# Low halves of the feed-forward weight split moved from the vector engine to a ScalarE negation plus accumulating DMAs on the GpSimd queue

A Trainium2 kernel in raw Bass, reviewed for correctness before it was run.

## The reference

~~~python
import math
import jax, jax.numpy as jnp
from jax import lax
import numpy as np
D_MODEL = 1024
BATCH = 1
SEQ = 1024
DEPTH = 2
DEC_BATCH = 1
DEC_SEQ = 64
PAST_LEN = 512
CHUNK = 64
WIDTH_A = 512
WIDTH_B = 512
MIX_WIDTH = WIDTH_A + WIDTH_B
SSM_GROUP_CH = 16
SSM_GROUPS = WIDTH_A // SSM_GROUP_CH
SSM_STATE = 64
POOL_WINDOWS = (2, 4, 8, 16)
POOL_GROUPS = len(POOL_WINDOWS)
POOL_GROUP_CH = WIDTH_B // POOL_GROUPS
POOL_HIST = max(POOL_WINDOWS) - 1
D_FF = 4 * D_MODEL
RMS_EPS = 1e-5
DT_MIN = 1e-3
DT_MAX = 1e-1
kernel_name = "s5_pool_hybrid_stream_step"
def rmsnorm(x, g):
    xf = x.astype(jnp.float32)
    y = xf * lax.rsqrt(jnp.mean(xf * xf, axis=-1, keepdims=True) + RMS_EPS)
    return (y * g.astype(jnp.float32)).astype(x.dtype)
def _scan_op(e1, e2):
    a1, b1 = e1
    a2, b2 = e2
    return a1 * a2, a2 * b1 + b2
def s5_mixer(u, h0, lam_re, lam_im, log_dt, b_re, b_im, c_re, c_im, d, w_glu):
    bsz, L, _ = u.shape
    f32 = jnp.float32
    lam = lax.complex(lam_re.astype(f32), lam_im.astype(f32))
    dt = jnp.exp(log_dt.astype(f32))[:, None]
    lam_dt = lam * dt
    lam_bar = jnp.exp(lam_dt)
    b = lax.complex(b_re.astype(f32), b_im.astype(f32))
    b_bar = ((lam_bar - 1.0) / lam)[..., None] * b
    c = lax.complex(c_re.astype(f32), c_im.astype(f32))
    blk = min(L, CHUNK)
    nblk = L // blk
    ug = u.astype(f32).reshape(bsz, nblk, blk, SSM_GROUPS, SSM_GROUP_CH).transpose(1, 0, 2, 3, 4)
    lam_pow = jnp.exp(lam_dt[None] * jnp.arange(1, blk + 1, dtype=f32)[:, None, None])
    a_elems = jnp.broadcast_to(lam_bar, (bsz, blk, SSM_GROUPS, SSM_STATE))
    def step(h, u_blk):
        bu = jnp.einsum('btgc,gpc->btgp', u_blk.astype(jnp.complex64), b_bar)
        _, hs = lax.associative_scan(_scan_op, (a_elems, bu), axis=1)
        hs = hs + lam_pow[None] * h[:, None]
        y = jnp.einsum('gcp,btgp->btgc', c, hs).real
        return hs[:, -1], y
    h_last, ys = lax.scan(step, h0, ug)
    y = ys.transpose(1, 0, 2, 3, 4).reshape(bsz, L, WIDTH_A)
    y = y + d.astype(f32) * u.astype(f32)
    z = jax.nn.gelu(y)
    out = z * jax.nn.sigmoid(z @ w_glu.astype(f32))
    return out.astype(u.dtype), h_last
def pool_mixer(u, hist, start_pos, w_pool, scale):
    bsz, L, _ = u.shape
    full = jnp.concatenate([hist.astype(u.dtype), u], axis=1)
    ff = full.astype(jnp.float32)
    cs0 = jnp.concatenate([jnp.zeros((bsz, 1, WIDTH_B), jnp.float32), lax.cumsum(ff, axis=1)], axis=1)
    pos = jnp.arange(L) + start_pos
    groups = []
    for k, w in enumerate(POOL_WINDOWS):
        sl = slice(k * POOL_GROUP_CH, (k + 1) * POOL_GROUP_CH)
        wsum = cs0[:, POOL_HIST + 1:POOL_HIST + 1 + L, sl] - cs0[:, POOL_HIST + 1 - w:POOL_HIST + 1 - w + L, sl]
        cnt = jnp.minimum(pos + 1, w).astype(jnp.float32)[None, :, None]
        groups.append(wsum / cnt)
    pooled = jnp.stack(groups, axis=2)
    diff = pooled - u.astype(jnp.float32).reshape(bsz, L, POOL_GROUPS, POOL_GROUP_CH)
    y = jnp.einsum('blkc,kcd->blkd', diff, w_pool.astype(jnp.float32)).reshape(bsz, L, WIDTH_B)
    y = y * scale.astype(jnp.float32)
    new_hist = full[:, -POOL_HIST:]
    return y.astype(u.dtype), new_hist
def trunk_layer(x, h0, pool_hist, start_pos, g_mix, g_ffn, w_in, lam_re, lam_im, log_dt,
                b_re, b_im, c_re, c_im, d, w_glu, w_pool, pool_scale, w_out, w_ff1, w_ff2):
    hn = rmsnorm(x, g_mix)
    proj = hn @ w_in
    u_a = proj[..., :WIDTH_A]
    u_b = proj[..., WIDTH_A:]
    y_a, h_last = s5_mixer(u_a, h0, lam_re, lam_im, log_dt, b_re, b_im, c_re, c_im, d, w_glu)
    y_b, new_hist = pool_mixer(u_b, pool_hist, start_pos, w_pool, pool_scale)
    x = x + jnp.concatenate([y_a, y_b], axis=-1) @ w_out
    hf = rmsnorm(x, g_ffn)
    x = x + jnp.square(jax.nn.relu(hf @ w_ff1)) @ w_ff2
    return x, h_last, new_hist
def setup_inputs(seed: int = 0) -> dict:
    key = jax.random.key(seed)
    ks = jax.random.split(key, 24)
    f32 = jnp.float32
    nrm = lambda k, s, sc: jax.random.normal(k, s, f32) * sc
    n_idx = jnp.arange(SSM_STATE, dtype=f32)
    lam_re = -0.5 + 0.01 * jax.random.normal(ks[5], (DEPTH, SSM_GROUPS, SSM_STATE), f32)
    lam_im = math.pi * n_idx[None, None, :] + 0.01 * jax.random.normal(ks[6], (DEPTH, SSM_GROUPS, SSM_STATE), f32)
    log_dt = jax.random.uniform(ks[7], (DEPTH, SSM_GROUPS), f32, math.log(DT_MIN), math.log(DT_MAX))
    return {
        "x_prompt": nrm(ks[0], (BATCH, SEQ, D_MODEL), 1.0),
        "x_sample": nrm(ks[1], (DEC_BATCH, DEC_SEQ, D_MODEL), 1.0),
        "state_ssm_re": nrm(ks[2], (DEPTH, DEC_BATCH, SSM_GROUPS, SSM_STATE), 0.1),
        "state_ssm_im": nrm(ks[3], (DEPTH, DEC_BATCH, SSM_GROUPS, SSM_STATE), 0.1),
        "state_pool": nrm(ks[4], (DEPTH, DEC_BATCH, POOL_HIST, WIDTH_B), 1.0),
        "g_mix": 1.0 + nrm(ks[8], (DEPTH, D_MODEL), 0.02),
        "g_ffn": 1.0 + nrm(ks[9], (DEPTH, D_MODEL), 0.02),
        "w_in": nrm(ks[10], (DEPTH, D_MODEL, MIX_WIDTH), D_MODEL ** -0.5),
        "ssm_lambda_re": lam_re,
        "ssm_lambda_im": lam_im,
        "ssm_log_dt": log_dt,
        "ssm_b_re": nrm(ks[11], (DEPTH, SSM_GROUPS, SSM_STATE, SSM_GROUP_CH), (2 * SSM_GROUP_CH) ** -0.5),
        "ssm_b_im": nrm(ks[12], (DEPTH, SSM_GROUPS, SSM_STATE, SSM_GROUP_CH), (2 * SSM_GROUP_CH) ** -0.5),
        "ssm_c_re": nrm(ks[13], (DEPTH, SSM_GROUPS, SSM_GROUP_CH, SSM_STATE), (2 * SSM_STATE) ** -0.5),
        "ssm_c_im": nrm(ks[14], (DEPTH, SSM_GROUPS, SSM_GROUP_CH, SSM_STATE), (2 * SSM_STATE) ** -0.5),
        "ssm_d": nrm(ks[15], (DEPTH, WIDTH_A), 1.0),
        "w_glu": nrm(ks[16], (DEPTH, WIDTH_A, WIDTH_A), WIDTH_A ** -0.5),
        "w_pool": nrm(ks[17], (DEPTH, POOL_GROUPS, POOL_GROUP_CH, POOL_GROUP_CH), POOL_GROUP_CH ** -0.5),
        "pool_scale": 1.0 + nrm(ks[18], (DEPTH, WIDTH_B), 0.05),
        "w_out": nrm(ks[19], (DEPTH, MIX_WIDTH, D_MODEL), MIX_WIDTH ** -0.5),
        "w_ff1": nrm(ks[20], (DEPTH, D_MODEL, D_FF), D_MODEL ** -0.5),
        "w_ff2": nrm(ks[21], (DEPTH, D_FF, D_MODEL), D_FF ** -0.5),
        "g_final": 1.0 + nrm(ks[22], (D_MODEL,), 0.02),
    }
def reference(x_prompt, x_sample, state_ssm_re, state_ssm_im, state_pool, g_mix, g_ffn, w_in,
              ssm_lambda_re, ssm_lambda_im, ssm_log_dt, ssm_b_re, ssm_b_im, ssm_c_re, ssm_c_im,
              ssm_d, w_glu, w_pool, pool_scale, w_out, w_ff1, w_ff2, g_final):
    f32 = jnp.float32
    xp = x_prompt
    xs = x_sample
    p_re, p_im, p_pool, s_re, s_im, s_pool = [], [], [], [], [], []
    for l in range(DEPTH):
        lw = (g_mix[l], g_ffn[l], w_in[l], ssm_lambda_re[l], ssm_lambda_im[l], ssm_log_dt[l],
              ssm_b_re[l], ssm_b_im[l], ssm_c_re[l], ssm_c_im[l], ssm_d[l], w_glu[l], w_pool[l],
              pool_scale[l], w_out[l], w_ff1[l], w_ff2[l])
        h0_p = jnp.zeros((xp.shape[0], SSM_GROUPS, SSM_STATE), jnp.complex64)
        hist_p = jnp.zeros((xp.shape[0], POOL_HIST, WIDTH_B), xp.dtype)
        xp, hp_last, hist_p_new = trunk_layer(xp, h0_p, hist_p, 0, *lw)
        p_re.append(hp_last.real)
        p_im.append(hp_last.imag)
        p_pool.append(hist_p_new)
        h0_s = lax.complex(state_ssm_re[l].astype(f32), state_ssm_im[l].astype(f32))
        xs, hs_last, hist_s_new = trunk_layer(xs, h0_s, state_pool[l], PAST_LEN, *lw)
        s_re.append(hs_last.real)
        s_im.append(hs_last.imag)
        s_pool.append(hist_s_new)
    y_prompt = rmsnorm(xp, g_final)
    y_sample = rmsnorm(xs, g_final)
    new_p_ssm_re = jnp.stack(p_re, axis=0)
    new_p_ssm_im = jnp.stack(p_im, axis=0)
    new_p_pool = jnp.stack(p_pool, axis=0)
    new_s_ssm_re = jnp.stack(s_re, axis=0)
    new_s_ssm_im = jnp.stack(s_im, axis=0)
    new_s_pool = jnp.stack(s_pool, axis=0)
    return (y_prompt, y_sample, new_p_ssm_re, new_p_ssm_im, new_p_pool, new_s_ssm_re, new_s_ssm_im, new_s_pool)
_drawn_inputs = setup_inputs
def setup_inputs(seed=0):
    import zlib
    import numpy as np
    out = dict(_drawn_inputs(seed))
    spreads = {}
    factors = {'ssm_lambda_re': 3.14, 'ssm_c_re': 3.127, 'ssm_c_im': 3.169, 'g_final': 2.815}
    for name, (base, spread) in spreads.items():
        noise = np.random.default_rng([zlib.crc32(name.encode()), seed]).standard_normal(out[name].shape)
        drawn = base * np.exp(spread * noise) if base else spread * noise
        out[name] = __import__('jax').numpy.asarray(drawn.astype(out[name].dtype))
    for name, factor in factors.items():
        out[name] = (out[name] * factor).astype(out[name].dtype)
    return out
~~~

## The kernel before

This version passed the check below.

Parts that the change does not touch are left out, as marked.

~~~python
from contextlib import ExitStack
import numpy as np
import concourse.bass as bass
from concourse import mybir
F32 = mybir.dt.float32
F32R = mybir.dt.float32r
ALU = mybir.AluOpType
ACT = mybir.ActivationFunctionType
P = 128
DM = 1024
LAYERS = 2
SEQ, DSEQ = 1024, 64
BLK = 8
JP, JS = SEQ // BLK, DSEQ // BLK
J = JP + JS
JW = J + 1
T = BLK * J
TB = -(-T // 128)
KD = DM // P
KA = 4
DFF = 4 * DM
GROUPS, CH, ST = 32, 16, 64
GP = GROUPS // 2
EPS = 1e-5
CHUNKS = ((0, 3), (3, 6), (6, 8))
WIDE = 3 * J
B_WIN, B_WOB, B_GLU, B_WOA, B_FF = 0, 8, 12, 14, 18
FFC = DFF // P // KD
NC = 2 * FFC
NB = B_FF + 2 * KD * FFC
T_WIN, T_WOB, T_GLU, T_WOA, T_FF = 0, 8, 16, 20, 28
NT = T_FF + NC * (KA + KD)
NM = 17
C_LRE, C_LIM, C_LDT = 0, 16, 32
C_M = 48
C_BRE = C_M + NM * GP
C_BIM, C_CRE, C_CIM = C_BRE + 256, C_BRE + 512, C_BRE + 768
C_ID = C_BRE + 1024
C_HIST = C_ID + 128
C_RC = C_HIST + 64
NPP = C_RC + 64
L_FFN, L_NEXT, L_SCALE, NLP = 0, 8, 16, 20
D_D, D_INIT, ND = 0, 32, 64
TWO_PI = 6.283185307179586
# ... lines 45 to 47 left out
MAGIC = 12582912.0
KERNEL_AFTER = {3: 0, 4: 1, 6: 2, 7: 3}
def small_numbers():
    order = []
    def sums(phase):
        order.extend(("sum", phase, c) for c in range(3))
    def turns(l, q):
# ... lines 55 to 89 left out
def hybrid_trunk(nc, x_in, w_blocks, w_pool, prep_in, gain0, layer_in, dstate_in,
                 y_out, pool_out, ssm_out):
    x_hist = nc.dram_tensor("x_kept", (KD, P, T), F32, kind="Internal").ap()
    ua_dram = nc.dram_tensor("ua_dram", (KA * P, BLK, J), F32, kind="Internal").ap()
    ya_dram = nc.dram_tensor("ya_dram", (KA, P, 8, J), F32, kind="Internal").ap()
    bt_dram = nc.dram_tensor("bt_dram", (P, GP, 2, P), F32, kind="Internal").ap()
    rot_dram = nc.dram_tensor("rot_dram", (P, 4 * GP // 2 * J), F32, kind="Internal").ap()
    cy_dram = nc.dram_tensor("cy_dram", (LAYERS, P, GP, 2, P), F32, kind="Internal").ap()
    k_dram = nc.dram_tensor("k_dram", (LAYERS, CH, GROUPS, 240), F32, kind="Internal").ap()
    SM = small_numbers()
    with ExitStack() as ctx:
# ... lines 101 to 105 left out
        def sem(name):
            return ctx.enter_context(nc.semaphore(name))
# ... lines 108 to 119 left out
        H = KD * T
# ... lines 121 to 126 left out
        G = 3 * H
# ... lines 128 to 134 left out
        E = G + 4352 + GP * 2 * JW
# ... lines 136 to 143 left out
        class Prep:
            def __init__(self, l):
# ... lines 146 to 177 left out
                self.mag, self.th, self.k, self.r, self.s = (
                    at(f"prep_{n}_{l}", z + 272 * i, [P, NM, GP])
                    for i, n in enumerate(("mag", "phase", "turns", "reduced", "sine")))
                self.q = at(f"prep_small_{l}", z + 1360, [P, 12, GP])
        R = E + 8704
        raw = at("w_raw", R, [P, 2, 1024])
        whi = at("w_high", R + 2048, [P, 2, 1024], F32R)
        wlo = at("w_low", R + 4096, [P, 2, 1024], F32R)
        whi_last = at("w_high_last", H, [P, 2, 1024], F32R)
        wlo_last = at("w_low_last", H + 2048, [P, 2, 1024], F32R)
        A = R + 6144
        rms = at("rms", A, [P, T])
        late = at("dve_products_late", A, [P, 4, 4 * J])
        tr = at("work_r", A + 1088, [P, T])
        ts = at("work_s", A + 2176, [P, T])
        S = A + 3264
        ones = at("ones", S, [P, P])
        g0 = at("gain_0", S + 128, [P, KD])
        lp = at("layer_params", S + 136, [P, NLP])
        rmag = at("decay", S + 160, [P, GP])
        eps_col = at("epsilon", S + 176, [P, 1])
        dd = at("d_and_init", S + 184, [P, ND])
        by_token = at("rstd_by_token", G + 4352 + TB * P, [P, TB])
        diag = at("rstd_diagonal", G + 4352, [P, TB * P])
        prep_of = [Prep(l) for l in range(LAYERS)]
        ps = [ctx.enter_context(nc.psum_tensor(f"tile{i}", [P, 3, 512], F32)) for i in range(2)]
        sm = [ctx.enter_context(nc.psum_tensor(f"small{i}", [P, 512], F32)) for i in range(2)]
        raw_landed = [sem(f"raw_landed{i}") for i in range(2)]
        whi_made = sem("whi_made")
        wlo_made = sem("wlo_made")
        tile_done = sem("tile_done")
        tile_free = sem("tile_free")
        small_done = sem("small_done")
        small_free = sem("small_free")
        carry_done = sem("carry_done")
        carry_free = sem("carry_free")
        const_in = sem("const_in")
        x_in_s = [sem(f"x_in{i}") for i in range(KD)]
        sq_made = sem("sq_made")
        first_added = sem("first_added")
        sq_added = sem("sq_added")
        hhi_made = sem("hhi_made")
        h_made = sem("h_made")
        x_kept = sem("x_kept_s")
        rstd = sem("rstd")
        diag_made = sem("diag_made")
        ones_set = sem("ones_set")
        dve = sem("dve_step")
        pp_in = sem("pp_in")
# ... lines 227 to 280 left out
        def f32(ap):
            return ap.bitcast(F32)
        def halves(tile, flat, also=()):
            yield (tile[:, 0:2, 0:WIDE], flat[:, 0:2 * WIDE].rearrange("p (c n) -> p c n", c=2),
                   *(a[:, 0:2 * WIDE].rearrange("p (c n) -> p c n", c=2) for a in also))
            yield (tile[:, 2, 0:2 * J], flat[:, 2 * WIDE:T], *(a[:, 2 * WIDE:T] for a in also))
        class Steps:
            def __init__(self, eng, semaphore):
                self.eng, self.sem, self.n = eng, semaphore, 0
            def __call__(self, ins):
                ins.then_inc(self.sem, 1)
                self.n += 1
            def wait(self):
                if self.n:
                    self.eng.wait_ge(self.sem, self.n)
        def ff1_tile(l, cc, m):
            return l * NT + T_FF + 12 * cc + m
        def ff2_tile(l, cc, m):
            return l * NT + T_FF + 12 * cc + KA + m
        def ff_block(l, cc, n):
            return l * NB + B_FF + 8 * cc + n
        def w_parts(b):
            hi, lo = (whi_last, wlo_last) if b >= LAYERS * NB - 2 else (whi, wlo)
            return hi[:, b % 2, :], lo[:, b % 2, :]
        def last_tile(i):
            c, m = divmod(i, KD)
            a, b = CHUNKS[c]
            return c, m, slice(a * J, b * J), ps[i % 6 // 3][:, i % 3, 0:(b - a) * J]
        def folded(slot, half):
            return slot.rearrange("p (n k m) -> p k n m", n=2, k=KA)[:, 2 * half:2 * half + 2]
        def no_gaps(k):
            for f, g in ((slice(0, JP), slice(2, JP + 2)), (slice(JP, J), slice(JP + 4, J + 4))):
                yield (lambda flat: flat[:, k, :].rearrange("p (t j) -> p t j", j=J)[:, :, f]), ub[:, KA - 1 - k, :, g]
        PREP_CHUNKS = {cc: cc - 3 for cc in range(3, 7)}
        def doubled(step, tt, l, n, h, tmp):
            nh = 2 if h == slice(0, 2) else 1
            r = prep_of[l].rot if nh == 2 else prep_of[l].rot[:, h:h + 1]
            t0, t1 = (tmp[:, i, 0:nh * 8 * n].rearrange("p (h g j) -> p h g j", h=nh, j=n) for i in range(2))
            fr, fi = (r[:, :, i, :, n - 1:n].broadcast_to([P, nh, 8, n]) for i in range(2))
            sr, si = (r[:, :, i, :, 0:n] for i in range(2))
            for ri, (a, b, op) in enumerate(((sr, si, ALU.subtract), (si, sr, ALU.add))):
                step.wait()
                tt(t0, a, fr, ALU.mult)
                tt(t1, b, fi, ALU.mult)
                step.wait()
                tt(r[:, :, ri, :, n:2 * n], t0, t1, op)
        def first_rotations(step, copy, tt, l, sizes, tmp):
            d = prep_of[l]
            step.wait()
            for i in range(2):
                copy(d.rot[:, :, i, :, 0:1], d.phase[:, i, :].rearrange("p (h g) -> p h g", h=2).unsqueeze(3))
            for n in sizes:
                doubled(step, tt, l, n, slice(0, 2), tmp)
        block = ctx.enter_context(nc.Block())
        @block.sync
        def _(sp):
            def fetch(b):
                l, n = divmod(b, NB)
                if b > 1:
                    sp.wait_ge(wlo_made, b - 1)
                cc, n = divmod(n - B_FF, 8)
                if cc < 0 or n < KA:
                    src = w_blocks[b if cc < 0 else l * NB + B_FF + 16 * (cc // 2) + KA * (cc % 2) + n]
                    sp.dma_start(raw[:, b % 2, :], src).then_inc(raw_landed[b % 2], 16)
                else:
                    m = l * NB + B_FF + 16 * (cc // 2) + KD + 2 * (n - KA)
                    cols = slice(512 * (cc % 2), 512 * (cc % 2) + 512)
                    sp.dma_start(raw[:, b % 2, :].rearrange("p (a n) -> p a n", a=2),
                                 w_blocks[m:m + 2, :, cols].rearrange("a p n -> p a n")
                                 ).then_inc(raw_landed[b % 2], 16)
            def store_u(l, q):
                if l == 0 and q < 2:
                    sp.wait_ge(ua_made, q + 1)
                else:
                    sp.wait_ge(tile_free, l * NT + q + 1 + 2)
                sp.dma_start(ua_dram[q * P:(q + 1) * P].rearrange("a t j -> a (t j)"),
                             (tr, ts)[q % 2][:, :]).then_inc(ua_out, 16)
            def turn_u(l, q):
# ... lines 359 to 374 left out
            for l in range(LAYERS):
                LB, LT = l * NB, l * NT
# ... lines 377 to 417 left out
        def _(pe):
            def products(tile, slot, col, k, xh, xl, first, last):
                for n, (wt, xt) in enumerate(((whi, xh), (whi, xl), (wlo, xh))):
                    lhs = wt[:, slot, col * P:(col + 1) * P]
                    for c, (a, b) in enumerate(CHUNKS):
                        mm = pe.matmul(ps[tile][:, c, 0:(b - a) * J], lhs, xt[:, k, a * J:b * J],
                                       start=(first and n == 0), stop=(last and n == 2))
                return mm
            def product(tile, slot, col0, n_k, xh, xl, ready=None, backwards=False):
                order = list(range(n_k))[::-1] if backwards else list(range(n_k))
                for k in order:
                    if ready:
                        ready(k)
                    mm = products(tile, slot, col0 + k, k, xh, xl, k == order[0], k == order[-1])
                mm.then_inc(tile_done, 1)
            def tile_at(n):
                pe.wait_ge(tile_free, n + 1)
            def block_at(b):
                pe.wait_ge(wlo_made, b + 1)
            def small_at(n):
                pe.wait_ge(small_free, n + 1)
                return sm[n % 2]
            def sum_part(phase, c):
                a, b = CHUNKS[c]
                out = small_at(SM["sum", phase, c])
                if phase:
                    pe.wait_ge(sq_added, 7 * phase)
                else:
                    pe.wait_ge(first_added, KD - 1)
                pe.matmul(out[:, 0:(b - a) * J], ones[:, :], rms[:, a * J:b * J],
                          start=True, stop=True).then_inc(small_done, 1)
            def token_sums():
                out = small_at(SM["token sums"])
                pe.wait_ge(first_added, KD - 1)
                for i in range(TB):
                    n = min(P, T - P * i)
                    mm = pe.matmul(out[0:n, i:i + 1], rms[:, P * i:P * i + n], ones[:, 0:1], start=True, stop=True)
# ... lines 455 to 501 left out
            for l in range(LAYERS):
                LB, LT = l * NB, l * NT
# ... lines 504 to 537 left out
                for t in range(0 if l else 2, KD):
# ... lines 539 to 565 left out
                    if t >= KD - 2:
                        fold(t - (KD - 2))
                def half_tile(b0, t0, n, xh, xl, ready=None, backwards=False):
                    if n % 2 == 0:
                        block_at(LB + b0 + n // 2)
# ... lines 571 to 651 left out
                for n in range(KD):
                    half_tile(B_WOA, T_WOA, n, yah, yal, None if n else lambda k: pe.wait_ge(ya_made, l * KA + k + 1))
                pe.wait_ge(carry_free, l * GP + GP)
                for cc in range(NC):
# ... lines 656 to 674 left out
                    for m in range(2):
                        tile_at(n + m)
                        for k in range(KA - 1):
                            if m == 0:
                                pe.wait_ge(hid_made, (l * NC + cc) * KA + k + 1)
                            products((n + m) % 2, 0, KA * m + k, k, ghi, glo, k == 0, False)
                    pe.wait_ge(hid_made, (l * NC + cc) * KA + KA)
                    for m in range(2):
                        products((n + m) % 2, 0, KA * m + KA - 1, KA - 1, ghi, glo, False, True).then_inc(tile_done, 1)
# ... lines 684 to 696 left out
            def last_products(i, ks):
                _, m, cols, out = last_tile(i)
                wh, wl = w_parts(ff_block(1, NC - 1, KA + m // 2))
                for k in ks:
                    lhs = slice((KA * (m % 2) + k) * P, (KA * (m % 2) + k + 1) * P)
                    for n, (wt, xt) in enumerate(((wh, ghi), (wh, glo), (wl, ghi))):
                        mm = pe.matmul(out, wt[:, lhs], xt[:, k, cols],
                                       start=(k == 0 and n == 0), stop=(k == KA - 1 and n == 2))
                return mm
            tile_at(ff2_tile(1, NC - 1, 0))
            for i in range(4):
                if i % 2 == 0:
                    block_at(ff_block(1, NC - 1, KA + i // 2))
                if i == 3:
                    tile_at(ff2_tile(1, NC - 1, 1))
                for k in range(KA - 1):
                    if i == 0:
                        pe.wait_ge(hid_made, LAYERS * NC * KA - KA + k + 1)
                    last_products(i, (k,))
            pe.wait_ge(hid_made, LAYERS * NC * KA)
            for i in range(4):
                last_products(i, (KA - 1,)).then_inc(last_done, 1)
            for i in range(4, 3 * KD):
                if i >= 6:
                    pe.wait_ge(last_free, i - 5)
                if i < KD and i % 2 == 0:
                    block_at(ff_block(1, NC - 1, KA + i // 2))
                last_products(i, range(KA)).then_inc(last_done, 1)
                if i >= KD and i % KD == 1:
                    last_sum(i // KD - 1)
            last_sum(2)
        @block.scalar
        def _(act):
            act.sem_inc(small_free, 2)
            def split_hi(b):
                act.wait_ge(raw_landed[b % 2], 16 * (b // 2 + 1))
                act.activation(w_parts(b)[0], raw[:, b % 2, :], ACT.Copy).then_inc(whi_made, 1)
            def fold_out(l, i):
                b = l * NB + B_WOB + i
                for half in range(2):
                    n = SM["fold", l, i, half]
                    act.wait_ge(small_done, n + 1)
                    act.activation(folded(raw[:, b % 2, :], half),
                                   sm[n % 2][:, :].rearrange("p (k n m) -> p k n m", k=2, n=2),
                                   ACT.Copy).then_inc(small_free, 1)
                act.wait_ge(small_free, n + 1 + 2)
            def ahead(b, last_tile):
                if b < LAYERS * NB:
                    act.wait_ge(tile_done, last_tile + 1)
                    split_hi(b)
            def finish(m, phase, gain, keep):
                if m > 2:
                    act.wait_ge(sq_added, 7 * (phase - 1) + m - 2)
                dst = (tr, ts)[m % 2] if m else rms
                act.activation(dst[:, :], x[:, m, :], ACT.Square).then_inc(sq_made, 1)
                if gain is not None:
                    act.activation(hhi[:, m, :], x[:, m, :], ACT.Copy, scale=gain[:, m:m + 1]).then_inc(hhi_made, 1)
                if keep is not None:
                    act.dma_start(keep, x[:, m, :]).then_inc(x_kept, 16)
            def roots(phase):
                for c, (a, b) in enumerate(CHUNKS):
                    n = SM["sum", phase, c]
                    act.wait_ge(small_done, n + 1)
                    act.activation(rms[:, a * J:b * J], sm[n % 2][:, 0:(b - a) * J], ACT.Sqrt,
                                   scale=1.0 / DM, bias=eps_col[:, :]).then_inc(small_free, 1)
            def token_roots():
                n = SM["token sums"]
# ... lines 764 to 768 left out
            def diagonal():
                act.wait_ge(rstd, 3)
                act.wait_ge(bc_in, 16)
                for i in range(TB):
                    act.activation(diag[:, P * i:P * i + P], prep_of[0].pp[:, C_ID:C_ID + P], ACT.Copy,
                                   scale=by_token[:, i:i + 1]).then_inc(diag_made, 1)
            def spread_out():
                for c, (a, b) in enumerate(CHUNKS):
                    n = SM["spread", c]
                    act.wait_ge(small_done, n + 1)
                    act.activation(rms[:, a * J:b * J], sm[n % 2][:, 0:(b - a) * J], ACT.Copy).then_inc(small_free, 1)
            def turns(l, q):
                d = prep_of[l]
# ... lines 782 to 788 left out
                for ri in range(2):
                    n = SM["turn", l, q, ri]
                    act.wait_ge(small_done, n + 1)
                    act.activation(d.bt[:, :, ri, :], sm[n % 2][:, :].rearrange("p (g n) -> p g n", n=P),
                                   ACT.Copy).then_inc(small_free, 1)
            def kernels(l, q):
                d = prep_of[l]
# ... lines 796 to 799 left out
                for gl in range(2):
                    n = SM["kernel", l, q, gl]
                    act.wait_ge(small_done, n + 1)
                    act.activation(d.kst[:, gl, :], sm[n % 2][:, 0:P], ACT.Copy).then_inc(small_free, 1)
            def drives(l, q):
                if l == 0 and q == 0:
                    act.wait_ge(first_rot, 1)
                for g in range(4 * q, 4 * q + 4):
                    n = SM["drive", l, g]
                    act.wait_ge(small_done, n + 1)
                    act.activation(w[:, g, :, 0:J], sm[n % 2][:, 0:2 * J].rearrange("p (r j) -> p r j", j=J),
                                   ACT.Copy).then_inc(small_free, 1)
            def mixes(l):
                act.wait_ge(lp_in, 16 * (l + 1))
                n = SM["mix", l]
                act.wait_ge(small_done, n + 1)
                for k in range(KA):
                    act.activation(wp[:, k, :], sm[n % 2][:, k * P:(k + 1) * P], ACT.Copy,
                                   scale=lp[:, L_SCALE + k:L_SCALE + k + 1]).then_inc(mix_step, 1)
                act.wait_ge(mix_step, KA * (l + 1))
                act.sem_inc(small_free, 1)
                act.sem_inc(mix_made, 1)
            def decays(l, q):
# ... lines 823 to 825 left out
                for a, b in ((1, JP), (JP + 1, JW)):
                    act.activation(decay[:, :, :, a:b],
                                   rmag[:, 4 * q:4 * q + 4].unsqueeze(2).unsqueeze(3).broadcast_to([P, 4, 2, b - a]),
                                   ACT.Copy).then_inc(decay_made, 1)
                if q == 0:
                    act.activation(decay[:, :, :, 0:JP + 1:JP],
                                   eps_col[:, :].unsqueeze(2).unsqueeze(3).broadcast_to([P, 4, 2, 2]),
                                   ACT.Copy, scale=0.0).then_inc(decay_made, 1)
            def exponents(l):
                d = prep_of[l]
                act.wait_ge(pp_in, 16 * (l + 1))
                act.activation(d.q[:, 0, :], d.pp[:, C_LDT:C_LDT + GP], ACT.Exp).then_inc(prep_a, 1)
            def sines(l):
# ... lines 839 to 841 left out
                act.activation(d.s[:, :, :], d.r[:, :, :], ACT.Sin).then_inc(prep_a, 1)
                act.activation(d.k[:, :, :], d.r[:, :, :], ACT.Sin, scale=0.5).then_inc(prep_a, 1)
            for m in range(KD):
                act.dma_start(x[:, m, :], x_in[m]).then_inc(x_in_s[m], 16)
            act.wait_ge(const_in, 16)
            def first_high(m):
                act.wait_ge(x_in_s[m], 16)
                act.activation(hhi[:, m, :], x[:, m, :], ACT.Copy, scale=g0[:, m:m + 1]).then_inc(hhi_made, 1)
            def first_square(m):
                if m > 2:
                    act.wait_ge(first_added, m - 2)
                act.activation(((tr, ts)[m % 2] if m else rms)[:, :], x[:, m, :], ACT.Square).then_inc(sq_made, 1)
            first_high(0)
            split_hi(0)
# ... lines 856 to 872 left out
            for l in range(LAYERS):
                LB, LT = l * NB, l * NT
# ... lines 875 to 930 left out
                def carried(q):
                    for u in range(4 * q, 4 * q + 4):
                        act.wait_ge(carry_done, l * GP + u + 1)
                        g = 2 * (u - u % 2) + u % 2
                        act.activation(ublk[:, g:g + 3:2, :], sm[u % 2][:, 0:2 * J].rearrange("p (n j) -> p n j", j=J),
                                       ACT.Copy).then_inc(carry_free, 1)
                    act.wait_ge(carry_free, l * GP + 4 * q + 4)
                    act.dma_start(ya_dram[q], ublk[:, 8 * q:8 * q + 8, :]).then_inc(ya_out[q], 16)
# ... lines 939 to 941 left out
                def z(q):
                    act.wait_ge(gelu_made, l * KA + q + 1)
                    act.activation(zhi[:, q, :], ya[:, q, :], ACT.Copy).then_inc(z_made, 1)
                if l == 0:
                    wob_ahead(0)
# ... lines 947 to 976 left out
                for m in range(KA):
# ... lines 978 to 983 left out
                    act.wait_ge(tile_free, LT + T_GLU + m + 1 + 2)
                    act.activation(yah[:, m, :], ya[:, m, :], ACT.Copy).then_inc(yah_made, 1)
                for m in range(KD):
                    act.wait_ge(tile_free, LT + T_WOA + m + 1 + 2)
# ... lines 988 to 1015 left out
            def last_roots(c):
# ... lines 1017 to 1019 left out
                act.activation(rms[:, a * J:b * J], sm[n % 2][:, 0:(b - a) * J], ACT.Sqrt,
                               scale=1.0 / DM, bias=eps_col[:, :]).then_inc(small_free, 1)
            for j in range(2):
                ahead(ff_block(1, NC - 1, KA + 2 + j), ff1_tile(1, NC - 1, KA - 1))
            for i in range(3 * KD):
                c, m, cols, _ = last_tile(i)
                act.wait_ge(last_free, i + 1)
                if m > 2:
                    act.wait_ge(sq_added, 21 + 7 * c + m - 2)
                act.activation(((tr, ts)[m % 2] if m else rms)[:, cols], x[:, m, cols], ACT.Square).then_inc(sq_made, 1)
                if c and m == 1:
                    last_roots(c - 1)
            last_roots(2)
            act.wait_ge(y_out_s, 16 * KD)
            act.wait_ge(hist_out_s, 16 * LAYERS)
            act.wait_ge(fin_out, 16 * LAYERS)
        @block.vector
        def _(v):
            step = Steps(v, dve)
            v.sem_inc(tile_free, 2)
            def tt(out, a, b, op):
                step(v.tensor_tensor(out, a, b, op))
            def copy(out, a):
                step(v.tensor_copy(out, a))
            def ttw(out, a, b, op):
                step.wait()
                tt(out, a, b, op)
            def split_lo(b):
                if b < LAYERS * NB:
                    v.wait_ge(whi_made, b + 1)
                    hi, lo = w_parts(b)
                    v.tensor_tensor(lo, raw[:, b % 2, :], f32(hi), ALU.subtract).then_inc(wlo_made, 1)
            def low_h(m, n, gain):
                v.wait_ge(hhi_made, n + 1)
                v.scalar_tensor_tensor(hlo[:, m, :], x[:, m, :], gain[:, m:m + 1], f32(hhi[:, m, :]),
                                       ALU.mult, ALU.subtract).then_inc(h_made, 1)
            def add_first(m):
                v.wait_ge(sq_made, m + 1)
                if m > 1:
                    v.wait_ge(first_added, m - 1)
                v.tensor_tensor(rms[:, :], rms[:, :], (tr, ts)[m % 2][:, :], ALU.add).then_inc(first_added, 1)
            def inverse(phase):
                for c, (a, b) in enumerate(CHUNKS):
                    v.wait_ge(small_free, SM["sum", phase, c] + 1 + 2)
                    v.reciprocal(rms[:, a * J:b * J], rms[:, a * J:b * J]).then_inc(rstd, 1)
                v.wait_ge(rstd, 3 * phase + 3)
            def over(ap, n):
                return ap.unsqueeze(1).broadcast_to([P, n, GP])
            def angles(l):
                d = prep_of[l]
# ... lines 1070 to 1093 left out
            def discretised(l):
# ... lines 1095 to 1139 left out
                v.tensor_scalar(d.nci[:, :, :], d.pp[:, C_CIM:C_CIM + 256].rearrange("p (g c) -> p g c", c=CH),
                                -1.0, None, ALU.mult).then_inc(tables_made, 1)
                step.wait()
                v.wait_ge(tables_made, l + 1)
            def rotations(l, piece, tmp=None):
                d = prep_of[l]
                tmp = d.rot_tmp if tmp is None else tmp
# ... lines 1147 to 1163 left out
            def drive_weights(l, q):
# ... lines 1165 to 1181 left out
                step.wait()
                v.tensor_tensor(d.xq[:, 1, :, :, :], t0, t1, ALU.add).then_inc(x_quart, 1)
                v.wait_ge(x_quart, l * 4 + q + 1)
            def carry_weights(l, q):
# ... lines 1186 to 1248 left out
            def scan(l, q):
# ... lines 1250 to 1261 left out
                v.tensor_tensor_scan(rows, decay[:, :, :, :].rearrange("p g r j -> p (g r j)"),
                                     rows, 0.0, ALU.mult, ALU.add).then_inc(scan_v, 1)
            def post(l, q, tmp=late):
                v.wait_ge(scan_v, l * 4 + q + 1)
# ... lines 1266 to 1292 left out
            for l in range(LAYERS):
                LB, LT = l * NB, l * NT
# ... lines 1295 to 1520 left out
            for j in range(2):
                split_lo(ff_block(1, NC - 1, KA + 2 + j))
            def last_square(m):
                a, b = CHUNKS[2]
# ... lines 1525 to 1527 left out
                v.tensor_tensor(rms[:, a * J:b * J], rms[:, a * J:b * J], (tr, ts)[m % 2][:, a * J:b * J],
                                ALU.add).then_inc(sq_added, 1)
            for i in range(3 * KD):
                c, m, cols, out = last_tile(i)
                v.wait_ge(last_done, i + 1)
                v.tensor_tensor(x[:, m, cols], out, x[:, m, cols], ALU.add).then_inc(last_free, 1)
                if c == 2 and m > 1:
                    last_square(m - 1)
                if c and m == 1:
                    last_inverse(c - 1)
                if c and m > 2:
                    ends = (0, 1, 3, 5, 6, 8)
                    outputs(c - 1, ends[m - 3], ends[m - 2] if c == 1 or m < KD - 1 else ends[m - 2] - 1)
            last_square(KD - 1)
            outputs(1, KD - 1, KD)
            last_inverse(2)
            outputs(2, 0, KD)
        @block.gpsimd
        def _(pool):
            def add_squares(phase):
                for m in range(1, KD):
                    pool.wait_ge(sq_made, 8 * phase + m + 1)
                    if m > 1:
                        pool.wait_ge(sq_added, 7 * (phase - 1) + m - 1)
                    pool.tensor_tensor(rms[:, :], rms[:, :], (tr, ts)[m % 2][:, :], ALU.add).then_inc(sq_added, 1)
            step = Steps(pool, pool_step)
            def tt(out, a, b, op):
                step(pool.tensor_tensor(out, a, b, op))
            def ttw(out, a, b, op):
                step.wait()
                tt(out, a, b, op)
            def copy(out, a):
                step(pool.tensor_copy(out, a))
            def fix_kernel(l, q):
                d = prep_of[l]
                diag = d.diag[:, :].rearrange("p (g a c) -> p g a c", a=2, c=CH)
                eye = (d.pp[:, C_ID:C_ID + P].rearrange("p (g c) -> p g c", g=4)[:, :, 0:CH]
                       .unsqueeze(2).broadcast_to([P, 4, 2, CH]))
                of = (dd[:, D_D + 8 * q:D_D + 8 * q + 8].rearrange("p (g a) -> p g a", a=2)
                      .unsqueeze(3).broadcast_to([P, 4, 2, CH]))
                if q == 0:
                    pool.wait_ge(bc_in, 16 * (l + 1))
                    pool.wait_ge(dd_in, 16 * (l + 1))
                step.wait()
                tt(diag, eye, of, ALU.mult)
                ttw(diag[:, 0:2], diag[:, 0:2], diag[:, 2:4], ALU.add)
                ttw(diag[:, 0], diag[:, 0], diag[:, 1], ALU.add)
                step.wait()
                pool.wait_ge(small_free, SM["kernel", l, q, 1] + 1 + 2)
                lag0 = d.kst[:, :, 0:CH]
                pool.tensor_tensor(lag0, lag0, diag[:, 0], ALU.add).then_inc(k_fixed, 1)
            def rotations_out():
                pool.wait_ge(rot_made, 4)
                pool.dma_start(rot_dram, prep_of[1].rot[:, :, :, :, :].rearrange("p h i g j -> p (h i g j)")
                               ).then_inc(rot_out, 16)
            def drive_weights_out(q):
                pool.wait_ge(small_free, SM["turn", 1, q, 1] + 1 + 2)
                pool.dma_start(bt_dram[:, 4 * q:4 * q + 4, :, :], prep_of[1].bt[:, :, :, :]).then_inc(bt_out, 16)
            def carry_weights_out(l, q):
                pool.wait_ge(y_quart, l * 4 + q + 1)
                for ri in range(2):
                    pool.dma_start(cy_dram[l, :, 4 * q:4 * q + 4, ri, :],
                                   prep_of[l].yq[:, ri, :, 1:BLK + 1, :].rearrange("p g m c -> p g (m c)")
                                   ).then_inc(cy_out, 16)
            def kernels_out(l, q):
                fix_kernel(l, q)
                pool.wait_ge(k_fixed, l * 4 + q + 1)
# ... lines 1595 to 1628 left out
            for q in range(4):
                carry_weights_out(0, q)
                if q < 3:
                    kernels_out(0, q)
            pool.wait_ge(cy_out, 128)
            pool.wait_ge(k_out, 192)
            pool.wait_ge(k_zero, 32)
            pool.wait_ge(tile_done, KD)
            for q in range(3):
                carry_in(0, q)
            kernels_out(0, 3)
            pool.wait_ge(k_out, 256)
            carry_in(0, 3)
            y_in(0, 0)
            y_in(0, 1)
            states_out(0)
            x_last_back(0)
            y_in(0, 2)
            y_in(0, 3)
            add_squares(1)
            rotations_out()
            for q in range(4):
                drive_weights_out(q)
                carry_weights_out(1, q)
                kernels_out(1, q)
            add_squares(2)
            pool.wait_ge(cy_out, 256)
            pool.wait_ge(k_out, 512)
            pool.wait_ge(tile_done, NT + KD)
            for q in range(4):
                carry_in(1, q)
            states_out(1)
            x_last_back(1)
            for q in range(4):
                y_in(1, q)
            add_squares(3)
            for c, (a, b) in enumerate(CHUNKS[:2]):
                cols = slice(a * J, b * J)
                for m in range(1, KD):
                    pool.wait_ge(sq_made, 32 + KD * c + m + 1)
                    if m > 1:
                        pool.wait_ge(sq_added, 21 + 7 * c + m - 1)
                    pool.tensor_tensor(rms[:, cols], rms[:, cols], (tr, ts)[m % 2][:, cols], ALU.add).then_inc(sq_added, 1)
def _frames(xp, xs):
    d = xp.shape[-1]
    a = np.concatenate([xp.reshape(JP, BLK, d), xs.reshape(JS, BLK, d)], axis=0)
    return np.ascontiguousarray(a.transpose(2, 1, 0)).reshape(d // P, P, T)
def _lhs(wt, k0, n_k, m):
    return wt[k0 * P:(k0 + n_k) * P, m * P:(m + 1) * P].reshape(n_k, P, P).transpose(1, 0, 2).reshape(P, n_k * P)
def _pairs(a):
    return np.moveaxis(a.reshape(GP, 2, ST, *a.shape[2:]), 0, 2).reshape(P, GP, *a.shape[2:])
def kernel(**inputs):
    import concourse.bacc as bacc
    from concourse.bass_utils import run_bass_kernel_spmd as run
    a = {k: np.asarray(v) for k, v in inputs.items()}
    f = np.float32
    x_in = _frames(a["x_prompt"][0], a["x_sample"][0])
    blocks = []
    for l in range(LAYERS):
        w_in, w_out, w_glu = a["w_in"][l], a["w_out"][l], a["w_glu"][l]
        blocks += [_lhs(w_in, 0, KD, m) for m in (0, 1, 2, 3, 7, 6, 5, 4)]
        for wt, k0, n in ((w_out, KA, KD), (w_glu, 0, KA), (w_out, 0, KD)):
            blocks += [np.concatenate([_lhs(wt, k0, KA, m), _lhs(wt, k0, KA, m + 1)], 1) for m in range(0, n, 2)]
        for c in range(FFC):
            blocks += [_lhs(a["w_ff1"][l], 0, KD, KD * c + m) for m in range(KD)]
            blocks += [_lhs(a["w_ff2"][l], KD * c, KD, m) for m in range(KD)]
    blocks += blocks[:2]
# ... lines 1696 to 1708 left out
    for l in range(LAYERS):
# ... lines 1710 to 1722 left out
        dstate[l, :, D_D:D_D + GROUPS] = np.tile(d, (BLK, 1))
# ... lines 1724 to 1729 left out
    args = [nc.dram_tensor(n, v.shape, F32, kind="ExternalInput").ap() for n, v in arrays.items()]
    outs = {"y_t": (KD, P, T), "pool_t": (LAYERS, P, 128), "ssm_t": (LAYERS, P, 64)}
    args += [nc.dram_tensor(n, s, F32, kind="ExternalOutput").ap() for n, s in outs.items()]
# ... lines 1733 to 1743 left out
~~~

## The change

The vector engine is relieved of the `raw - hi` subtraction for all feed-forward weight blocks. ScalarE writes the negated rounded weight into the low slot, and an accumulating DMA issued from GpSimd adds the raw weight on top, which leaves the same remainder as before. Readiness of a block is looked up through `low_ready`, which chooses between the vector engine's counter and a per-slot DMA counter. The GpSimd program interleaves these adds with the square sums and the layer-1 table stores, so that no engine waits on work queued behind it.

~~~diff
--- before.py
+++ after.py
@@ -204,8 +204,10 @@
         sm = [ctx.enter_context(nc.psum_tensor(f"small{i}", [P, 512], F32)) for i in range(2)]
         raw_landed = [sem(f"raw_landed{i}") for i in range(2)]
         whi_made = sem("whi_made")
         wlo_made = sem("wlo_made")
+        wneg_made = sem("wneg_made")
+        wlo_added = [sem(f"wlo_added{i}") for i in range(2)]
         tile_done = sem("tile_done")
         tile_free = sem("tile_free")
         small_done = sem("small_done")
         small_free = sem("small_free")
@@ -298,8 +300,16 @@
         def ff2_tile(l, cc, m):
             return l * NT + T_FF + 12 * cc + KA + m
         def ff_block(l, cc, n):
             return l * NB + B_FF + 8 * cc + n
+        def by_adders(b):
+            return b < LAYERS * NB and b % NB >= B_FF
+        def low_ready(eng, b):
+            l, n = divmod(b, NB)
+            if by_adders(b):
+                eng.wait_ge(wlo_added[b % 2], 16 * (l * (NB - B_FF) // 2 + (n - B_FF) // 2 + 1))
+            else:
+                eng.wait_ge(wlo_made, l * B_FF + n + 1)
         def w_parts(b):
             hi, lo = (whi_last, wlo_last) if b >= LAYERS * NB - 2 else (whi, wlo)
             return hi[:, b % 2, :], lo[:, b % 2, :]
         def last_tile(i):
@@ -336,9 +346,9 @@
         def _(sp):
             def fetch(b):
                 l, n = divmod(b, NB)
                 if b > 1:
-                    sp.wait_ge(wlo_made, b - 1)
+                    low_ready(sp, b - 2)
                 cc, n = divmod(n - B_FF, 8)
                 if cc < 0 or n < KA:
                     src = w_blocks[b if cc < 0 else l * NB + B_FF + 16 * (cc // 2) + KA * (cc % 2) + n]
                     sp.dma_start(raw[:, b % 2, :], src).then_inc(raw_landed[b % 2], 16)
@@ -432,9 +442,9 @@
                 mm.then_inc(tile_done, 1)
             def tile_at(n):
                 pe.wait_ge(tile_free, n + 1)
             def block_at(b):
-                pe.wait_ge(wlo_made, b + 1)
+                low_ready(pe, b)
             def small_at(n):
                 pe.wait_ge(small_free, n + 1)
                 return sm[n % 2]
             def sum_part(phase, c):
@@ -730,8 +740,10 @@
             act.sem_inc(small_free, 2)
             def split_hi(b):
                 act.wait_ge(raw_landed[b % 2], 16 * (b // 2 + 1))
                 act.activation(w_parts(b)[0], raw[:, b % 2, :], ACT.Copy).then_inc(whi_made, 1)
+                if by_adders(b):
+                    act.activation(w_parts(b)[1], raw[:, b % 2, :], ACT.Copy, scale=-1.0).then_inc(wneg_made, 1)
             def fold_out(l, i):
                 b = l * NB + B_WOB + i
                 for half in range(2):
                     n = SM["fold", l, i, half]
@@ -1044,9 +1056,9 @@
             def ttw(out, a, b, op):
                 step.wait()
                 tt(out, a, b, op)
             def split_lo(b):
-                if b < LAYERS * NB:
+                if b < LAYERS * NB and not by_adders(b):
                     v.wait_ge(whi_made, b + 1)
                     hi, lo = w_parts(b)
                     v.tensor_tensor(lo, raw[:, b % 2, :], f32(hi), ALU.subtract).then_inc(wlo_made, 1)
             def low_h(m, n, gain):
@@ -1543,14 +1555,26 @@
             last_inverse(2)
             outputs(2, 0, KD)
         @block.gpsimd
         def _(pool):
-            def add_squares(phase):
+            def add_squares(phase, blocks):
                 for m in range(1, KD):
                     pool.wait_ge(sq_made, 8 * phase + m + 1)
                     if m > 1:
                         pool.wait_ge(sq_added, 7 * (phase - 1) + m - 1)
                     pool.tensor_tensor(rms[:, :], rms[:, :], (tr, ts)[m % 2][:, :], ALU.add).then_inc(sq_added, 1)
+                    if m in blocks:
+                        add_low(blocks[m])
+            def add_low(b):
+                l, n = divmod(b, NB)
+                pool.wait_ge(wneg_made, l * (NB - B_FF) + n - B_FF + 1)
+                pool.dma_start(w_parts(b)[1], raw[:, b % 2, :], accum_op=ALU.add).then_inc(wlo_added[b % 2], 16)
+            def add_lows(l, after):
+                for n in range(2, 8 * NC - (0 if l else 2)):
+                    add_low(l * NB + B_FF + n)
+                    cc, n = divmod(n, 8)
+                    if l == 0:
+                        after(cc, n)
             step = Steps(pool, pool_step)
             def tt(out, a, b, op):
                 step(pool.tensor_tensor(out, a, b, op))
             def ttw(out, a, b, op):
@@ -1644,15 +1668,19 @@
             states_out(0)
             x_last_back(0)
             y_in(0, 2)
             y_in(0, 3)
-            add_squares(1)
-            rotations_out()
-            for q in range(4):
-                drive_weights_out(q)
-                carry_weights_out(1, q)
-                kernels_out(1, q)
-            add_squares(2)
+            add_squares(1, {5: B_FF, 7: B_FF + 1})
+            def tables_out(cc, n):
+                if cc == 2 and n == 7:
+                    rotations_out()
+                if cc in PREP_CHUNKS and n == 5:
+                    drive_weights_out(PREP_CHUNKS[cc])
+                    carry_weights_out(1, PREP_CHUNKS[cc])
+                if cc - 1 in PREP_CHUNKS and n == 0:
+                    kernels_out(1, PREP_CHUNKS[cc - 1])
+            add_lows(0, tables_out)
+            add_squares(2, {})
             pool.wait_ge(cy_out, 256)
             pool.wait_ge(k_out, 512)
             pool.wait_ge(tile_done, NT + KD)
             for q in range(4):
@@ -1660,9 +1688,10 @@
             states_out(1)
             x_last_back(1)
             for q in range(4):
                 y_in(1, q)
-            add_squares(3)
+            add_squares(3, {5: NB + B_FF, 7: NB + B_FF + 1})
+            add_lows(1, None)
             for c, (a, b) in enumerate(CHUNKS[:2]):
                 cols = slice(a * J, b * J)
                 for m in range(1, KD):
                     pool.wait_ge(sq_made, 32 + KD * c + m + 1)
~~~

## The check

The check is the build for the chip, then a run in the instruction-level simulator with its race detector on. The run must end, and the outputs must be finite and agree with the reference within bounds. The ways it can end:

A. it passes
B. a data race: two accesses to the same memory (SBUF, PSUM or DRAM) that nothing orders, a PSUM bank conflict among them
C. a semaphore race: a wait that different increments can meet, or an increment or clear that is not ordered with a wait and can change what the wait sees
D. deadlock or hang: instructions wait on each other for ever, whether the build finds the cycle, the simulator stops, or the run times out
E. NaN or inf turns up in an output or on the way
F. wrong values: finite, but they differ from the reference by more than the check allows
G. a read of memory that was never written or still holds another tile's data, or an access out of bounds
H. the build refuses the kernel: no space, an operand or instruction that the hardware rules do not allow, or a check of the builder such as low-precision accumulation
I. the chip stops the program with an error

## The review, before the run

**Sizes.** `FFC` = 4, `NC` = 8, `NB` = 18 + 64 = 82 and `B_FF` = 18. Each layer has 64 feed-forward blocks: b = 18..81 in layer 0 and b = 100..163 in layer 1. `by_adders` is true for all of them, and `split_lo` now skips all of them, so every one needs exactly one `add_low`.

**Counting the adds (highest risk).**
- `add_squares(1, {5: B_FF, 7: B_FF + 1})` covers n = 0 and 1 of layer 0.
- `add_lows` runs `range(2, 8 * NC - (0 if l else 2))`. For l = 0 this is `range(2, 62)`, so n = 2..61. For l = 1 it is `range(2, 64)`, so n = 2..63.
- Layer 1 gets its first two from `add_squares(3, {5: NB + B_FF, 7: NB + B_FF + 1})`, which makes 64.
- Layer 0 gets 62. Blocks n = 62 and 63 (b = 80 and 81) would have to come from the square sums that follow, but that call is `add_squares(2, {})`. Nothing else calls `add_low`.

**What the waits then see.**
- `low_ready` for b = 80 (l = 0, offset 62) waits for `wlo_added[0]` >= 16 * (31 + 1) = 512. Layer 0 issues 31 adds on slot 0 (offsets 0, 2, ..., 60), which gives 496. Block 81 likewise wants 512 on slot 1 and gets 496.
- TensorE reaches `block_at` for the second half of the last ff2 chunk and stops.
- SyncE stops in `fetch(82)` on `low_ready(sp, b - 2)`.
- GpSimd sits in `add_squares(2, {})`. It can add the early squares, then waits for a `sq_made` that needs x from tile 4, which needs block 80.
- The next increment of slot 0 is `add_low(100)`. It lies behind `pool.wait_ge(tile_done, NT + KD)`, which needs layer 1 to have begun. The cycle is closed, and no other increment can meet the wait.

The cut of two in layer 0 fits adds that belong between the squares of phase 2. ACT can overwrite slot 0 only after ff2 tile 1 and slot 1 only after tile 3. The dictionary that would carry those adds is empty.

**Checked and found safe.**
- Parity: `NB` and `B_FF` are even, so `b % 2` equals the offset's parity and the per-slot index `(n - B_FF) // 2` is right. The DVE count `l * B_FF + n + 1` matches 18 splits per layer.
- `wneg_made`: one increment per block in block order, and the wait `l * 64 + offset + 1` matches.
- Two DMAs on one `wlo_added` semaphore: add b+2 follows `wneg_made`, `raw_landed` and `fetch(b+2)`, which waited for add b. They cannot mix.
- ACT writing `wlo`: TensorE's use of block b-2 ended before `ahead` let `split_hi` run, as for `whi`. `wlo_last` is covered by the same ff1 wait.
- `raw` reuse: `fetch(b+2)` waits for the add, which follows both activations that read `raw`.
- `whi` read by TensorE: it is now ordered through the later `wneg_made` of the same in-order ACT queue. This is slightly weaker in form than before.
- Adds at m = 5 and m = 7 in phases 1 and 3 fit the release of the w_out blocks, at two tiles per block.
- `tables_out`: `kernels_out(1, 3)` falls at cc = 7, n = 0, inside the range, so all four quarters are stored.
- Numerics: rounding is symmetric, so `scale=-1.0` gives minus hi, and adding raw gives the former remainder.
- Legality: the Trainium skill's page on DMA allows accumulate and cast only from GpSimd, and a float32r destination counts as a cast. The DMA is issued there. Accumulate and cast together in one DMA is the one build-time doubt.

**Least trusted place.** The bound of `add_lows` for layer 0, taken together with `add_squares(2, {})`.

Chances: A 3%, B 4%, C 1%, D 83%, E 1%, F 2%, G 1%, H 4%, I 1%.

Forecast: D

## The result

The version deadlocked.

~~~text
DeadlockException: Deadlock detected!
simulate(): machine quiescent with 17 timeline(s) still parked — deadlock:
  core 0 I-14527: parked on SemWait { wait: SyncWait { sync_type: semaphore, id: 108, ant_name: Some("tile_free"), wait_mode: sem_ge_imm, wait_value: Some(123), wait_reg: None }, receive_overhead_ns: 4 }
  core 0 I-16549: parked on SemWait { wait: SyncWait { sync_type: semaphore, id: 107, ant_name: Some("tile_done"), wait_mode: sem_ge_imm, wait_value: Some(121), wait_reg: None }, receive_overhead_ns: 7 }
  core 0 I-16550: parked on DeviceAcquire { device: Engine { engine: DVE, component: WAIT_STAGE }, role: OTHER, parts: DeviceParts { mask: 65535, mode: 0 } }
  core 0 I-16552: parked on DeviceAcquire { device: Engine { engine: DVE, component: WAIT_STAGE }, role: OTHER, parts: DeviceParts { mask: 65535, mode: 0 } }
  core 0 I-16554: parked on DeviceAcquire { device: Engine { engine: DVE, component: WAIT_STAGE }, role: OTHER, parts: DeviceParts { mask: 65535, mode: 0 } }
  core 0 I-16555: parked on DeviceAcquire { device: Engine { engine: DVE, component: WAIT_STAGE }, role: OTHER, parts: DeviceParts { mask: 65535, mode: 0 } }
  core 0 I-16557: parked on DeviceAcquire { device: Engine { engine: DVE, component: WAIT_STAGE }, role: OTHER, parts: DeviceParts { mask: 65535, mode: 0 } }
  core 0 I-16559: parked on DeviceAcquire { device: Engine { engine: DVE, component: WAIT_STAGE }, role: OTHER, parts: DeviceParts { mask: 65535, mode: 0 } }
  core 0 I-16561: parked on DeviceAcquire { device: Engine { engine: DVE, component: WAIT_STAGE }, role: OTHER, parts: DeviceParts { mask: 65535, mode: 0 } }
  core 0 I-16562: parked on DeviceAcquire { device: Engine { engine: DVE, component: WAIT_STAGE }, role: OTHER, parts: DeviceParts { mask: 65535, mode: 0 } }
  core 0 I-16569: parked on DeviceAcquire { device: Engine { engine: DVE, component: ISSUE_QUEUE }, role: OTHER, parts: DeviceParts { mask: 65535, mode: 0 } }
  core 0 I-17937: parked on SemWait { wait: SyncWait { sync_type: semaphore, id: 122, ant_name: Some("sq_made"), wait_mode: sem_ge_imm, wait_value: Some(21), wait_reg: None }, receive_overhead_ns: 8 }
  core 0 I-378: parked on SemWait { wait: SyncWait { sync_type: semaphore, id: 105, ant_name: Some("wlo_added0"), wait_mode: sem_ge_imm, wait_value: Some(512), wait_reg: None }, receive_overhead_ns: 0 }
  core 0 I-7161: parked on SemWait { wait: SyncWait { sync_type: semaphore, id: 105, ant_name: Some("wlo_added0"), wait_mode: sem_ge_imm, wait_value: Some(512), wait_reg: None },
~~~

## The repair

A later version passed the same check. Against the failing version:

~~~diff
--- before.py
+++ after.py
@@ -1563,19 +1563,19 @@
                         pool.wait_ge(sq_added, 7 * (phase - 1) + m - 1)
                     pool.tensor_tensor(rms[:, :], rms[:, :], (tr, ts)[m % 2][:, :], ALU.add).then_inc(sq_added, 1)
                     if m in blocks:
                         add_low(blocks[m])
             def add_low(b):
                 l, n = divmod(b, NB)
                 pool.wait_ge(wneg_made, l * (NB - B_FF) + n - B_FF + 1)
                 pool.dma_start(w_parts(b)[1], raw[:, b % 2, :], accum_op=ALU.add).then_inc(wlo_added[b % 2], 16)
             def add_lows(l, after):
-                for n in range(2, 8 * NC - (0 if l else 2)):
+                for n in range(2, 8 * NC - (2, 0)[l]):
                     add_low(l * NB + B_FF + n)
                     cc, n = divmod(n, 8)
                     if l == 0:
                         after(cc, n)
             step = Steps(pool, pool_step)
             def tt(out, a, b, op):
                 step(pool.tensor_tensor(out, a, b, op))
             def ttw(out, a, b, op):
                 step.wait()
@@ -1673,19 +1673,19 @@
             def tables_out(cc, n):
                 if cc == 2 and n == 7:
                     rotations_out()
                 if cc in PREP_CHUNKS and n == 5:
                     drive_weights_out(PREP_CHUNKS[cc])
                     carry_weights_out(1, PREP_CHUNKS[cc])
                 if cc - 1 in PREP_CHUNKS and n == 0:
                     kernels_out(1, PREP_CHUNKS[cc - 1])
             add_lows(0, tables_out)
-            add_squares(2, {})
+            add_squares(2, {1: NB - 2, 3: NB - 1})
             pool.wait_ge(cy_out, 256)
             pool.wait_ge(k_out, 512)
             pool.wait_ge(tile_done, NT + KD)
             for q in range(4):
                 carry_in(1, q)
             states_out(1)
             x_last_back(1)
             for q in range(4):
                 y_in(1, q)
~~~

## Which parts matter

Each of these was run through the same check:

- only the part of the repair at lines 1572 to 1572 (from `for n in range(2, 8 * NC - (0 if l else 2)):`) of the failing version: deadlocked, as before
- only the part of the repair at lines 1682 to 1682 (from `add_squares(2, {})`) of the failing version: passed the check

## Why

**Fault.** Layer 0 has 64 feed-forward blocks, b = 18 to 81, but the GpSimd program issues only 62 of the accumulating DMAs that complete their low halves.

`add_squares(1, {5: B_FF, 7: B_FF + 1})` covers offsets 0 and 1. `for n in range(2, 8 * NC - (0 if l else 2)):` with `NC` = 8 and l = 0 covers offsets 2 to 61. Offsets 62 and 63 (b = 80 and 81) were left for the next square sums, and that call is `add_squares(2, {})`. `split_lo` skips these blocks because `by_adders` holds for them, so no line raises `wlo_added` for them.

**Arithmetic of the message.** For b = 80, `low_ready` asks `wlo_added[0]` for 16 * (62 // 2 + 1) = 512. Offsets 0, 2, ..., 60 give 31 adds, which is 496. Both printed waits on `wlo_added0` for 512 are this call. In code they are TensorE's `block_at` before the tiles that use b = 80, and SyncE's `fetch(82)` through `low_ready(sp, b - 2)`.

Block 80 is chunk 7, index 6 = `KA + 2`, so it serves ff2 tiles m = 4 and 5. `ff2_tile(0, 7, 4)` is 28 + 84 + 4 + 4 = 120. The remaining waits follow from that tile:
- `tile_done` for 121 is the wait for tile 120 to finish. The instructions parked on DVE's wait stage and issue queue stand with it.
- `tile_free` for 123 matches the form `+ 1 + 2` for tile 120. The line that issues it is among those left out.
- `sq_made` for 21 is 8 * 2 + 4 + 1, so GpSimd is at m = 4 of `add_squares(2, {})`.

**Waiter and holder.** TensorE's wait stands before tile 120. In GpSimd's order the next increment of slot 0 is `add_low(100)`, inside `add_squares(3, ...)`. It comes after `add_squares(2, {})` and after `pool.wait_ge(tile_done, NT + KD)`, that is, 132 tiles. GpSimd waits at m = 4 for a square that needs tile 120, and tile 120 waits for an add that no line issues. Even the later add, which would lift the count to 512 with the wrong block, cannot be reached.

**Repair.** The change to `add_squares(2, {1: NB - 2, 3: NB - 1})` passed the check alone. It issues the adds for b = 80 after square 1 and for b = 81 after square 3, both before the m = 4 wait. Slot 0 can then reach 512 without waiting on tile 120.

This is a cure. The DMA that raises the semaphore also adds `raw` onto the negated high half, so the waiting engines get the data as well as the count.

The change from `(0 if l else 2)` to `(2, 0)[l]` yields the same values, 2 and 0. Alone it deadlocked as before, and it has no part in the cure.

**Not settled.** The message does not name the engine of each instruction; that mapping is read off from the semaphores and values. Extending `add_lows` to all 64 offsets before the squares was not run. GpSimd would then wait for block 81's negation while `sq_added` stands at 7, and ScalarE's `finish` at m = 3 of phase 2 waits for 8. Whether block 81's split comes before that wait is in lines left out.

## On a chip

A chip would be expected to hang too: the code has no add for block 80, and the next add on slot 0 lies behind the cycle, so TensorE and SyncE would wait without end. This rests on the code's counts and on the Trainium skill's page on debugging hangs, which names unsatisfiable semaphore waits as a cause; no chip run is shown.

## The review in hindsight

The review was right, in both letter and cause. The deciding step was setting the number of adds against the number of blocks per layer: "Layer 0 gets 62. Blocks n = 62 and 63 (b = 80 and 81) would have to come from the square sums that follow, but that call is `add_squares(2, {})`."

It then put numbers on the wait, 512 against 496, and the message prints 512 on `wlo_added0`. It also placed GpSimd inside the phase-2 squares, waiting on a square that needs ff2 tile 4, which agrees with the printed `sq_made` value of 21. It checked the next possible increment, `add_low(100)`, and showed that it lies behind the `tile_done` wait, which closed the escape by a later count.

Its remark that the cut of two fits adds between the phase-2 squares is what the repair does. Its one build-time doubt, accumulate and cast in a single DMA, did not come about: the repaired version keeps that DMA and passed.

## What to carry to other kernels

When work moves from one engine to another and its issue is spread over several places, list every item and find the one line that issues it, layer by layer. A loop bound that leaves out a few items at the end is a promise that another call supplies them, so open that call's arguments and check. Then set the total of increments against the largest wait value. A missing increment may leave an engine parked several queues away from the gap, so work each parked value back to its tile or block.
